# A change to a kernel

A Trainium2 kernel in raw Bass. Each change is traced through the code before it is run; then its result is given, and at the end why.

## The inputs

From the reference program:

~~~python
D_MODEL = 2048
BATCH = 1
SEQ = 256
DEPTH = 2
MIX_WIDTH = D_MODEL
EPS = 1e-6
LRU_WIDTH = MIX_WIDTH // 2
LRU_BLOCKS = 8
LRU_BLOCK_W = LRU_WIDTH // LRU_BLOCKS
CONV_W = 4
LRU_C = 8.0
MLSTM_WIDTH = MIX_WIDTH // 2
MLSTM_HEADS = 4
MLSTM_DV = MLSTM_WIDTH // MLSTM_HEADS
MLSTM_DK = MLSTM_DV // 2
MLSTM_QK = MLSTM_HEADS * MLSTM_DK
MLSTM_CHUNK = 128
AB_IN = 2 * LRU_WIDTH + 2 * MLSTM_QK + 2 * MLSTM_WIDTH + 2 * MLSTM_HEADS
SB_HEADS = 16
SB_HEAD_DIM = MIX_WIDTH // SB_HEADS
SB_BLOCK = 128
FFN_HIDDEN = ((8 * D_MODEL // 3 + 255) // 256) * 256
kernel_name = "hybrid_rglru_mlstm_stickbreaking_adaln"
_drawn_inputs = setup_inputs
def setup_inputs(seed: int = 0) -> dict:
    key = jax.random.key(seed)
    ks = jax.random.split(key, 24)
    f32 = jnp.float32
    ne, no = (DEPTH + 1) // 2, DEPTH // 2
    def nrm(k, shape, scale):
        return jax.random.normal(k, shape, f32) * scale
    u = jax.random.uniform(ks[13], (ne, LRU_WIDTH), f32, 0.9, 0.999)
    mlstm_gate_b = jnp.stack([nrm(ks[14], (ne, MLSTM_HEADS), 0.1),
                              jax.random.uniform(ks[15], (ne, MLSTM_HEADS), f32, 3.0, 6.0)], axis=1)
    return {
        "x": nrm(ks[0], (BATCH, SEQ, D_MODEL), 1.0),
        "c": nrm(ks[1], (BATCH, D_MODEL), 1.0),
        "ada_w": nrm(ks[2], (DEPTH, 2, D_MODEL, 3 * D_MODEL), 0.5 * D_MODEL ** -0.5),
        "ada_b": nrm(ks[3], (DEPTH, 2, 3 * D_MODEL), 0.02),
        "norm_g": 1.0 + nrm(ks[4], (DEPTH, 2, D_MODEL), 0.02),
        "final_g": 1.0 + nrm(ks[5], (D_MODEL,), 0.02),
        "ffn_w1": nrm(ks[6], (DEPTH, D_MODEL, FFN_HIDDEN), D_MODEL ** -0.5),
        "ffn_w3": nrm(ks[7], (DEPTH, D_MODEL, FFN_HIDDEN), D_MODEL ** -0.5),
        "ffn_w2": nrm(ks[8], (DEPTH, FFN_HIDDEN, D_MODEL), FFN_HIDDEN ** -0.5),
        "ab_w_in": nrm(ks[9], (ne, D_MODEL, AB_IN), D_MODEL ** -0.5),
        "ab_w_out": nrm(ks[10], (ne, MIX_WIDTH, D_MODEL), MIX_WIDTH ** -0.5),
        "lru_conv_w": nrm(ks[11], (ne, CONV_W, LRU_WIDTH), CONV_W ** -0.5),
        "lru_conv_b": nrm(ks[12], (ne, LRU_WIDTH), 0.02),
        "lru_gate_w": nrm(ks[16], (ne, 2, LRU_BLOCKS, LRU_BLOCK_W, LRU_BLOCK_W), LRU_BLOCK_W ** -0.5),
        "lru_gate_b": nrm(ks[17], (ne, 2, LRU_WIDTH), 0.02),
        "lru_lambda": jnp.log(u) - jnp.log1p(-u),
        "mlstm_gate_b": mlstm_gate_b,
        "mlstm_norm_g": 1.0 + nrm(ks[18], (ne, MLSTM_WIDTH), 0.02),
        "sb_w_qkv": nrm(ks[19], (no, D_MODEL, 3 * SB_HEADS * SB_HEAD_DIM), D_MODEL ** -0.5),
        "sb_w_out": nrm(ks[20], (no, SB_HEADS * SB_HEAD_DIM, D_MODEL), (SB_HEADS * SB_HEAD_DIM) ** -0.5),
    }
def setup_inputs(seed=0):
    import zlib
    import numpy as np
    out = dict(_drawn_inputs(seed))
    spreads = {}
    factors = {'norm_g': 4.498,
     'final_g': 7.544,
     'lru_conv_b': 8.0,
     'lru_gate_b': 8.0,
     'mlstm_norm_g': 27.36}
    for name, (base, spread) in spreads.items():
        noise = np.random.default_rng([zlib.crc32(name.encode()), seed]).standard_normal(out[name].shape)
        drawn = base * np.exp(spread * noise) if base else spread * noise
        out[name] = __import__('jax').numpy.asarray(drawn.astype(out[name].dtype))
    for name, factor in factors.items():
        out[name] = (out[name] * factor).astype(out[name].dtype)
    return out
~~~

## The kernel

This version passes the check below. Parts that the changes do not touch are left out, as marked.

~~~python
from contextlib import ExitStack
import concourse.bass as bass
from concourse import mybir
ALU = mybir.AluOpType
ACT = mybir.ActivationFunctionType
AX = mybir.AxisListType
F32 = mybir.dt.float32
F32R = mybir.dt.float32r
P = 128
T = 256
D = 2048
KT = D // P
FFN = 5632
FT = FFN // P
EPS = 1e-6
HM = 4
DK = 128
DV = 256
DH = 128
LT = 8
LRU_C = 8.0
GROUPS = [16, 16, 12]
CH = 4
HALF = D // 2
HK = KT // 2
NEVER = -1e30
CREDIT = 4
EARLY = 2 * KT
RSTD_STEP = 1
CONST_STEP = 3
UP = [2 * n // CH for n in GROUPS]
DOWN = KT // CH
FFN_BODIES = sum(UP) + DOWN * len(GROUPS)
# ... lines 34 to 39 left out
BODIES = FFN1 + FFN_BODIES
LAST_UPDATE = [None, OUT0, FFN0 + FFN_BODIES - DOWN, OUT1, BODIES - DOWN]
UPDATES = {"out0": 0, "down0": KT, "out1": KT * 4, "down1": KT * 5}
STORED = {"q": (0, 0, 0, 8, float(DH) ** -0.5), "k": (4, 0, 4, 8, 1.0)}
FULL = ("o", "x_branch", "y_branch")
FULL_UNITS = (2, 2, 2, 2, 2, 3, 1, 2, 1, 2, 2, 2, 1, 1, 1, 1, 1, 2, 2, 2, 2, 2, 2, 2)
FULL_PE = {0: [("gate_sums", None)], 1: [("gate_rows", None)], 3: [("head", 0)], 5: [("head", 1)], 7: [("head", 2)], 9: [("head", 3)],
           11: [("head", 4)], 12: [("lru", 0)], 13: [("head_roots", None)], 14: [("lru", 1)], 15: [("mlstm_out", None)],
           16: [("lru", 2)], 18: [("lru", 3)]}
FULL_ACT_FIRST = {11: [("head", 4)], 13: [("lru_roots", 0)], 15: [("lru_roots", 1)], 17: [("lru_roots", 2)], 18: [("lru_out", 0)],
                  19: [("lru_roots", 3), ("lru_out", 1)], 20: [("lru_out", 2), ("lru_out", 3)], 21: [("lru_out", 4)],
                  22: [("lru_out", 5)], 23: [("lru_out", 6)]}
FULL_ACT = {1: [("gate_rows", None)], 3: [("head", 0)], 5: [("head", 1)], 7: [("head", 2)], 9: [("head", 3)], 12: [("lru", 0)],
            13: [("head_roots", None)], 14: [("lru", 1)], 16: [("mlstm_low", None), ("lru", 2)], 18: [("lru", 3)],
            23: [("lru_out", 7)]}
FULL_DVE = {1: [("gate_sums", None)], 2: [("gate_rows", None)], 4: [("head", 0)], 6: [("head", 1)], 8: [("head", 2)],
# ... lines 56 to 61 left out
FULL_RING = 6
FULL_RINGED = 36
FULL_LOADS = 9
def run_stream(eng, body, between):
    def bodies(first, count, kind, pair=0, units=0, q=0, i0=0):
        with eng.Fori(0, count) as i:
            body(i + first, kind, q, i + i0, i * (units // 2) + pair, units)
    def ffn(first, layer):
        up, down = f"up{layer}", f"down{layer}"
        def group(q, pair, units):
            b = q * (UP[0] + DOWN) + first
            peel = 0 if q else 1
            if peel:
                body(b, up, q, 0, pair, units, True)
            with eng.Fori(peel, UP[0]) as i:
                body(b + i, up, q, i, i + pair, units)
            units = 0 if layer else units
            with eng.Fori(0, DOWN) as i:
                body(b + UP[0] + i, down, q, i, i + (pair + UP[0]), units)
# ... lines 81 to 120 left out
def split_lead(n, s):
    return n + (s + 2) // CH, (s + 2) % CH
def second_width(kind, s, i):
    if "short" in kind and (s < 2 or not isinstance(i, int) or i < DOWN - 1):
        return (GROUPS[2] - HK) * P
    return HALF
def full_units(slot):
    first = EARLY + sum(FULL_UNITS[:slot])
    return range(first, first + FULL_UNITS[slot])
def splits_ahead(n, s, kind, units):
    if kind in FULL:
        return split_lead(n, s)[0] == OUT0
    return units >= 0 or s < 2
def bass_trunk(nc, xT, c_row, wts, ada, ada_b, norm_g, wgate, conv, lru_w, lru_b, lam, gate_b, mnorm_g, out):
    with ExitStack() as ctx:
        def sb(name, shape, dt=F32):
            return ctx.enter_context(nc.sbuf_tensor(name, shape, dt))
        def sem(name):
            return ctx.enter_context(nc.semaphore(name))
        ps = ctx.enter_context(nc.psum_tensor("ps", [P, 8, 512], F32))
        x = sb("x", [P, KT, T])
        with nc.sbuf_tensor("hn_full", [P, KT, T], F32) as hn_full, nc.sbuf_tensor("lru_space", [P, KT, T], F32) as lru_space:
            pass
        hn = sb("hn", [P, KT, 2, T], F32R)
        with nc.sbuf_tensor("mid_space", [P, KT, 2, T], F32) as mid_space:
# ... lines 146 to 148 left out
        with nc.sbuf_tensor("adaw_more", [P, FULL_RING - 2, D], F32) as adaw_more:
            pass
        whigh = sb("whigh", [P, 4, HALF], F32R)
        wlow = sb("wlow", [P, 4, HALF], F32R)
# ... lines 153 to 155 left out
        mod = sb("mod", [P, 12 * KT])
        dots = sb("dots", [P, 8])
        gains = sb("gains", [P, 5, KT])
        slope = sb("slope", [P, KT])
        rstd = sb("rstd", [P, 2])
        warm = sb("warm", [P, 1])
        head2_squares = sb("head2_squares", [P, T])
        ones = sb("ones", [P, P])
        minus = sb("minus", [P, P])
        ident = sb("ident", [P, P])
        tri = sb("tri", [P, P])
        shut = sb("shut", [P, 2, P])
        pick = sb("pick", [P, HM, HM])
        epsb = sb("epsb", [P, 1])
        convw = sb("convw", [P, LT, 5])
        lrub = sb("lrub", [P, 2, LT])
        lamb = sb("lamb", [P, LT])
        lamt = sb("lamt", [P, 4, LT])
        lruc = sb("lruc", [P, 2, LT])
        mng = sb("mng", [P, 8])
        gb = sb("gb", [HM, 2])
        gcol = sb("gcol", [P, 2, HM])
        weight_loaded = [sem(f"weight_loaded{s}") for s in range(CH)]
        ada_loaded = [sem(f"ada_loaded{s}") for s in range(2)]
        more_loaded = [sem(f"more_loaded{s}") for s in range(FULL_RING - 2)]
        names = """c_loaded norm_consts_loaded small_loaded lru_w_loaded stored
            extra_loaded x_squared squares_added start_scaled start_ready start_done qk_summed v_summed v_stored
            high_ready low_ready halves_multiplied chunks_evicted half_added half_stored
            unit_done mod_added c_ready consts_ready pick_ready
            square_step variance_ready std_ready rstd_ready rstd_spread slope_ready scaled_ready
            hn_high_ready hn_ready final_ready
            silu_ready hidden_product hidden_high hidden_ready
            lam_abs lam_exp lam_ready
            gates_summed gate_halves gate_rows forget_abs forget_exp forget_log
            decay_rows gate_cols gate_cols_read m_scores_raw m_weights m_scored m_products m_floor_ready m_den_abs m_normed
            m_squared m_square_summed m_meansq m_roots m_rstd_rows m_rstd_spread m_gated m_out m_high
            conv_tap conv_ready lru_gates_ready lru_tanh lru_decay lru_a_ready lru_in_gated lru_root_in
            lru_roots lru_in lru_state lru_out lru_high mixer_low
                        s_scores s_abs s_exp1 s_log s_softplus s_masked s_logits s_probs
            s_out s_high s_low dve_chain pool_chain""".split()
        S = {n: sem(n) for n in names}
        x_loaded = [sem(f"x_loaded{q}") for q in range(4)]
        O, X, Y = (work[:, i:i + 8, :] for i in (8, 16, 24))
        GW, XC = lru_space[:, 0:8, :], lru_space[:, 8:16, :]
        def flat(ap):
            return ap.rearrange("p a t -> p (a t)")
        def work_tile(i):
            return flat(work[:, bass.ds(i, 1), :])
# ... lines 204 to 208 left out
        def m_square_sum(h):
            return head2_squares[:, :] if h == 2 else work[:, 30 + h, :]
        def lru_gates(n):
            return ps[:, 6 + n % 2, 0:T], ps[:, 6 + n % 2, T:2 * T]
        s_vtok = flat(work[:, 12:16, :]).rearrange("p (j n) -> p j n", j=2)
        def s_soft(w):
            return flat(work[:, 16 + 3 * w:19 + 3 * w, :]).rearrange("p (h n) -> p h n", h=2)
        def s_tmp(w):
            return flat(work[:, 22 + 3 * w:25 + 3 * w, :]).rearrange("p (h n) -> p h n", h=2)
        def row(i):
            return work[0:HM, 24 + i if i < 6 else 26 + i, :]
        gate_sum = work[0:2 * HM, 31, :]
        rstd_row = ps[:, 7, 0:T]
        squares_sum = work[:, 31, :]
        square = work[:, 32, :]
        wg = work[:, 30, 0:8 * KT].rearrange("p (k g) -> p k g", g=8)
        extra = flat(work[:, 16:24, :])
        start_squares = work[:, 0:KT, :]
        rstd_full = work[:, 31, :]
        def mod_vec(i, m=slice(0, KT)):
            return mod[:, i * KT:i * KT + KT][:, m]
        def units_count(v):
            return (v + 1) * KT
        def unit_place(u):
            slot = (u + 2) % 4
            if slot < 2:
                return adaw[:, slot, :], ada_loaded[slot], u // 4
            return raw[:, slot, :], weight_loaded[slot], u // 4
        def full_place(u):
            k = u - EARLY
            slot = k % FULL_RING if k < FULL_RINGED else k % 2
            if slot < 2:
                return adaw[:, slot, :], ada_loaded[slot], EARLY_LOADS + (k // FULL_RING if k < FULL_RINGED
                                                                          else FULL_RINGED // FULL_RING + (k - FULL_RINGED) // 2)
            return adaw_more[:, slot - 2, :], more_loaded[slot - 2], k // FULL_RING
        def start_place(k):
            slot = (k + 2) % 3
            return (extra, S["extra_loaded"]) if slot == 2 else (raw[:, slot, :], weight_loaded[slot])
        EARLY_LOADS = EARLY // 4
        START_LOADS = KT // 3
        ADA_LOADS = EARLY_LOADS + FULL_LOADS - (EARLY + sum(FULL_UNITS)) // 2
        def weight_count(n, s):
            return (n + (EARLY_LOADS if s >= 2 else START_LOADS)) * 16 + 16
        block = ctx.enter_context(nc.Block())
        @block.sync
        def _(sp):
            sp.dma_start(cact[:, :], c_row.to_broadcast([P, D])).then_inc(S["c_loaded"], 16)
            sp.dma_start(mod[:, :], ada_b).then_inc(S["norm_consts_loaded"], 16)
            sp.dma_start(gains[:, :, :], norm_g).then_inc(S["norm_consts_loaded"], 16)
            def load_unit(u):
                place, loaded, _ = full_place(u)
                k = u - EARLY
                if k < 2 or k >= FULL_RINGED + 2:
                    sp.wait_ge(S["unit_done"], u - 2 + 3)
                elif k >= FULL_RING:
                    sp.wait_ge(S["unit_done"], u - FULL_RING + 3)
                sp.dma_start(place, ada[u, :, :]).then_inc(loaded, 16)
            def full_body(n):
                for s in range(CH):
                    sp.wait_ge(S["halves_multiplied"], n * 8 + 2 * s + 2 + CREDIT)
                    sp.dma_start(raw[:, s, :], wts[n * CH + s + CH + KT, :, :]).then_inc(weight_loaded[s], 16)
                    for u in full_units(n * CH + s):
                        ahead = u + FULL_RING
                        if ahead < EARLY + FULL_RINGED + 2:
                            load_unit(ahead)
                        elif u >= EARLY + FULL_RINGED and u + 2 < EARLY + sum(FULL_UNITS):
                            load_unit(u + 2)
            def body(n, kind, q, i, pair, units, fresh=False, inner={}):
                if kind in FULL:
                    return full_body(n)
                for s in range(CH):
                    if units >= 0:
                        sp.wait_ge(S["low_ready"], n * 8 + 2 * s + 2)
                        sp.dma_start(raw[:, s, :], wts[bass.ds(n * CH + s + CH + KT, 1), :, :].rearrange("a p n -> p (a n)"))\
                          .then_inc(weight_loaded[s], 16)
                    for u in range(s * units // CH, (s + 1) * units // CH):
                        sp.wait_ge(S["unit_done"], pair * 2 + u + 1)
                        sp.dma_start(adaw[:, u % 2, :], ada[bass.ds(pair * 2 + u, 1), :, :].rearrange("a p n -> p (a n)"))\
                          .then_inc(ada_loaded[u % 2], 16)
            def between(name, c):
                if name == "prologue":
                    for k in range(KT):
                        for u in (2 * k, 2 * k + 1):
                            place, loaded, reused = unit_place(u)
                            if reused:
                                sp.wait_ge(S["unit_done"], u - 4 + 3)
                            sp.dma_start(place, ada[u, :, :]).then_inc(loaded, 16)
                        if k == 0:
                            for q in range(4):
                                sp.dma_start(x[:, 4 * q:4 * q + 4, :], xT[:, 4 * q:4 * q + 4, :]).then_inc(x_loaded[q], 16)
                        if k >= 3:
                            sp.wait_ge(S["start_done"], k - 2)
                        place, loaded = start_place(k)
                        sp.dma_start(place, wts[k, :, :]).then_inc(loaded, 16)
                    for s in range(CH):
                        if s < 2:
                            sp.wait_ge(S["start_done"], KT - 2 + s)
                        else:
                            sp.wait_ge(S["unit_done"], EARLY - 4 + (s - 2) + 3)
                        sp.dma_start(raw[:, s, :], wts[KT + s, :, :]).then_inc(weight_loaded[s], 16)
                    for u in range(EARLY, EARLY + FULL_RING):
                        load_unit(u)
                if name == "norm" and c == 4:
                    for j in range(4):
                        sp.wait_ge(S["final_ready"], 4 * j + 4)
                        sp.dma_start(out[:, 4 * j:4 * j + 4, :], x[:, 4 * j:4 * j + 4, :]).then_inc(S["stored"], 16)
                    sp.wait_ge(S["stored"], 64)
            run_stream(sp, body, between)
        @block.gpsimd
        def _(pool):
            pool.memset(ones[:, :], 1.0).then_inc(S["pool_chain"], 1)
            pool.memset(minus[:, :], -1.0).then_inc(S["pool_chain"], 1)
            pool.memset(epsb[:, :], EPS).then_inc(S["consts_ready"], 1)
            pool.memset(shut[:, :, :], NEVER).then_inc(S["pool_chain"], 1)
            pool.memset(pick[:, :, :], 0.0).then_inc(S["pool_chain"], 1)
            pool.wait_ge(S["pool_chain"], 4)
# ... lines 325 to 338 left out
                def squared(m):
                    xm = x[:, bass.ds(m, 1), :].rearrange("p a t -> p (a t)")
                    pool.wait_ge(S["chunks_evicted"], m + LAST_UPDATE[norm] * CH + 1 + CREDIT)
                    pool.wait_ge(S["square_step"], m * 2 + done + 1)
                    pool.tensor_tensor(square, xm, xm, ALU.mult).then_inc(S["square_step"], 1)
# ... lines 344 to 348 left out
            def between(name, c):
                if name == "norm":
                    squares(c)
                elif name == "scores":
                    for w in range(2):
                        pool.wait_ge(S["s_softplus"], c * 2 + w + 1)
                        for h in range(2):
                            for block in (slice(0, P), slice(T, T + P)):
                                m = s_soft(w)[:, h, block]
                                pool.affine_select(out=m, in_=m, compare_op=ALU.is_gt, fill=0.0, base=0,
                                                   pattern=[[1, P]], channel_multiplier=-1).then_inc(S["s_masked"], 1)
# ... lines 360 to 366 left out
        def _(act):
            def split(n, s, h, width=HALF):
                if h == 0:
                    act.wait_ge(weight_loaded[s], weight_count(n, s))
                if isinstance(n, int) and n == OUT0 and s < 2:
                    act.wait_ge(S["unit_done"], EARLY + FULL_RINGED + 2)
                else:
                    act.wait_ge(S["halves_multiplied"], n * 8 + 2 * s + h + 1)
                act.activation(whigh[:, (2 * s + h) % 4, 0:width], raw[:, s, h * HALF:h * HALF + width], ACT.Copy)\
                   .then_inc(S["high_ready"], 1)
            def full_body(n, kind, i):
                for s in range(CH):
# ... lines 379 to 394 left out
                    for stage in FULL_ACT.get(slot, ()):
                        between(*stage)
            def body(n, kind, q, i, pair, units, fresh=False, inner={}):
                if kind in FULL:
                    return full_body(n, kind, i)
# ... lines 400 to 416 left out
            def norm(i):
                act.wait_ge(S["consts_ready"], 5)
                act.activation(warm[:, :], epsb[:, :], ACT.Sqrt)
                act.wait_ge(S["variance_ready"], i + 1)
                act.activation(rstd[:, :], ps[:, 7, 0:2], ACT.Sqrt, scale=1.0 / D, bias=epsb[:, 0:1]).then_inc(S["std_ready"], 1)
                if i < 4:
                    for k in range(KT):
                        act.wait_ge(S["scaled_ready"], KT * (i - 1) + k + 1)
                        act.activation(hn[:, k, 0, :], work[:, k, :], ACT.Identity, bias=mod_vec(3 * i)[:, k:k + 1])\
                           .then_inc(S["hn_high_ready"], 1)
            def between(name, c):
# ... lines 428 to 434 left out
                elif name == "norm":
                    norm(c)
                elif name == "prologue":
                    for q in range(4):
                        part = slice(4 * q, 4 * q + 4)
                        act.wait_ge(x_loaded[q], 16)
                        act.activation(start_squares[:, part, :], x[:, part, :], ACT.Square).then_inc(S["x_squared"], 1)
                    act.wait_ge(S["consts_ready"], 5)
                    act.activation(warm[:, :], epsb[:, :], ACT.Sqrt)
                    act.wait_ge(S["variance_ready"], 1)
                    act.activation(rstd_full, ps[:, 7, 0:T], ACT.Sqrt, scale=1.0 / D, bias=epsb[:, 0:1]).then_inc(S["std_ready"], 1)
                    for k in range(KT):
                        if k == CONST_STEP:
                            act.wait_ge(S["lam_abs"], 1)
                            act.activation(lamt[:, 1, :], lamt[:, 0, :], ACT.Exp, scale=-1.0).then_inc(S["lam_exp"], 1)
                        act.wait_ge(S["start_scaled"], k + 1)
                        act.activation(hn_full[:, k, :], hn_full[:, k, :], ACT.Identity, bias=mod_vec(0)[:, k:k + 1])\
                           .then_inc(S["start_ready"], 1)
                    for b in range(4):
                        act.wait_ge(S["qk_summed"], b + 1)
                        act.activation(flat(work[:, 2 * b:2 * b + 2, :]), ps[:, b, :], ACT.Copy).then_inc(S["chunks_evicted"], 1)
                elif name == "gate_rows":
                    act.dma_start(flat(GW), lru_w).then_inc(S["lru_w_loaded"], 16)
                    act.wait_ge(S["forget_abs"], 1)
                    act.activation(row(2), row(1), ACT.Exp, scale=-1.0).then_inc(S["forget_exp"], 1)
                    act.wait_ge(S["forget_exp"], 1)
                    act.activation(row(2), row(2), ACT.Ln, bias=ones[0:HM, 0:1]).then_inc(S["forget_log"], 1)
                elif name == "head":
                    if c:
# ... lines 464 to 480 left out
                elif name == "mlstm_low":
                    for j in range(0, 8, 4):
                        act.wait_ge(S["m_out"], j + 4)
                        act.activation(mid[:, j:j + 4, 0, :], O[:, j:j + 4, :], ACT.Copy).then_inc(S["m_high"], 1)
                elif name == "lru":
                    act.wait_ge(S["lam_ready"], 1)
# ... lines 487 to 505 left out
                elif name == "lru_out":
                    act.wait_ge(S["lru_out"], c + 1)
                    act.activation(mid[:, 8 + c, 0, :], Y[:, c, :], ACT.Copy).then_inc(S["lru_high"], 1)
                elif name == "scores":
                    for w in range(2):
# ... lines 511 to 520 left out
                elif name in ("values", "last_values"):
                    for w in range(2):
                        act.wait_ge(S["s_out"], c * 2 + w + 1)
                        act.activation(mid[:, bass.ds(c * 4 + 2 * w, 2), 0, :],
                                       ps[:, 4 + 2 * w, :].rearrange("p (h t) -> p h t", h=2), ACT.Copy).then_inc(S["s_high"], 1)
            run_stream(act, body, between)
        @block.vector
        def _(dve):
            links = [0]
            def link(ins):
                links[0] += 1
                ins.then_inc(S["dve_chain"], 1)
                dve.wait_ge(S["dve_chain"], links[0])
            def split(n, s, h, width=HALF):
                dve.wait_ge(S["high_ready"], n * 8 + 2 * s + h + 1)
                half = (2 * s + h) % 4
                dve.tensor_tensor(wlow[:, half, 0:width], raw[:, s, h * HALF:h * HALF + width],
                                  whigh[:, half, 0:width].bitcast(F32), ALU.subtract).then_inc(S["low_ready"], 1)
            def add_unit(place, u, first):
                if u == 0 and first is not None:
                    dve.wait_ge(S["mod_added"], first)
                dve.tensor_tensor_reduce(out=place, in0=place, in1=cact[:, :], scale=1.0, scalar=0.0, op0=ALU.mult,
                                         op1=ALU.add, accum_out=dots[:, u:u + 1]).then_inc(S["unit_done"], 1)
            def add_to_mod(first, units):
                dve.wait_ge(S["unit_done"], first + units + 2)
                columns = mod[:, bass.ds(first, units)]
                dve.tensor_tensor(columns, columns, dots[:, 0:units], ALU.add).then_inc(S["mod_added"], units)
            def units_of(pair, units, s):
                for u in range(s * units // CH, (s + 1) * units // CH):
                    dve.wait_ge(ada_loaded[u % 2], (pair + (u // 2 + ADA_LOADS)) * 16 + 16)
                    add_unit(adaw[:, u % 2, :], u, pair * 2)
            def halves_sum(s):
                return ps[:, s, :].rearrange("p (h t) -> p t h", h=2)
            def sum_halves(dst, s):
                dve.tensor_reduce(dst, halves_sum(s), AX.X, ALU.add).then_inc(S["chunks_evicted"], 1)
            def update_x(n, s, kind, q, i):
                norm = {"out0": 0, "down0": 1, "out1": 2, "down1": 3}[kind]
                count = q * KT + i * CH + UPDATES[kind] + s
                m = bass.ds(i * CH + s, 1)
                gate = mod[:, bass.ds(i * CH + (s + (3 * norm + 2) * KT), 1)]
                dve.wait_ge(S["mod_added"], units_count(3 * norm + 2))
                tmp = work[:, 8 + s, :]
                xm = x[:, m, :].rearrange("p a t -> p (a t)")
                dve.scalar_tensor_tensor(tmp, ps[:, s, 0:T], gate, xm, ALU.mult, ALU.add).then_inc(S["half_added"], 1)
                dve.wait_ge(S["half_added"], count + 1)
                dve.scalar_tensor_tensor(xm, ps[:, s, T:2 * T], gate, tmp, ALU.mult, ALU.add).then_inc(S["chunks_evicted"], 1)
            def full_body(n, kind):
                first = full_units(n * CH)[0]
                def unit(u):
                    place, loaded, reused = full_place(u)
                    dve.wait_ge(loaded, reused * 16 + 16)
                    add_unit(place, u - first, first)
# ... lines 573 to 583 left out
                if n == IN0 + 5:
                    between(*FULL_DVE[24][0])
            def body(n, kind, q, i, pair, units, fresh=False, inner={}):
                if kind in FULL:
                    return full_body(n, kind)
# ... lines 589 to 652 left out
            def rstd_of(i):
                dve.wait_ge(S["std_ready"], i + 1)
                dve.reciprocal(rstd[:, :], rstd[:, :]).then_inc(S["rstd_ready"], 1)
                dve.wait_ge(S["rstd_spread"], i)
            def scaled(i, k):
                dve.scalar_tensor_tensor(work[:, k, :], x[:, k, :], slope[:, k:k + 1], rstd_row, ALU.mult, ALU.mult)\
                   .then_inc(S["scaled_ready"], 1)
            def low(i, k):
                dve.wait_ge(S["hn_high_ready"], KT * (i - 1) + k + 1)
                dve.scalar_tensor_tensor(hn[:, k, 1, :], work[:, k, :], mod_vec(3 * i)[:, k:k + 1],
                                         hn[:, k, 0, :].bitcast(F32), ALU.add, ALU.subtract).then_inc(S["hn_ready"], 1)
# ... lines 664 to 680 left out
            def between(name, c):
# ... lines 682 to 725 left out
                elif name == "gate_sums":
                    dve.wait_ge(S["gates_summed"], 1)
                    dve.tensor_copy(gate_sum, ps[0:2 * HM, 4, 0:T])\
                       .then_inc(S["gate_halves"], 1)
                elif name == "gate_rows":
                    dve.wait_ge(S["gate_rows"], 1)
                    dve.tensor_scalar(row(3), ps[0:HM, 4, 0:T], gb[:, 0:1], None, ALU.add)
                    dve.memset(row(4), 0.0)
                    link(dve.tensor_scalar(row(0), ps[0:HM, 4, T:2 * T], gb[:, 1:2], None, ALU.add))
                    dve.scalar_tensor_tensor(row(1), row(0), -1.0, row(0), ALU.mult, ALU.max).then_inc(S["forget_abs"], 1)
                    link(dve.tensor_scalar(row(0), row(0), 0.0, None, ALU.min))
                    dve.wait_ge(S["forget_log"], 1)
                    link(dve.tensor_tensor(row(0), row(0), row(2), ALU.subtract))
                    link(dve.tensor_tensor_scan(row(2), row(0), row(4), 0.0, ALU.add, ALU.add))
# ... lines 740 to 744 left out
                elif name == "head":
                    if c == 0:
                        dve.wait_ge(S["gate_cols"], 1)
                        dve.tensor_copy(gcol[:, :, :], ps[:, 6, 0:2 * HM].rearrange("p (a h) -> p a h", a=2)).then_inc(S["gate_cols_read"], 1)
                    if c:
                        dve.wait_ge(S["m_floor_ready"], c)
# ... lines 751 to 764 left out
                elif name == "gated":
                    dve.wait_ge(S["chunks_evicted"], (IN0 + 1) * CH + CH + CREDIT)
                    dve.wait_ge(S["m_normed"], HM)
                    for v in range(2):
                        o = O[:, v:8:2, :]
                        dve.scalar_tensor_tensor(o, o, 1.0, work[:, 4 * v:4 * v + 4, :], ALU.add, ALU.mult)\
                           .then_inc(S["m_gated"], 1)
                elif name == "head_roots":
                    dve.wait_ge(S["m_roots"], 1)
                    dve.reciprocal(row(6), row(6)).then_inc(S["m_rstd_rows"], 1)
                elif name == "mlstm_out":
                    dve.wait_ge(S["m_rstd_spread"], 1)
# ... lines 777 to 836 left out
        def _(pe):
# ... lines 838 to 882 left out
            def full_body(n):
                for s in range(CH):
                    pe.wait_ge(S["chunks_evicted"], n * CH + s + 1)
                    pe.wait_ge(weight_loaded[s], weight_count(n, s))
                    for k in range(KT):
                        ins = pe.matmul(ps[:, s, 0:T], raw[:, s, k * P:k * P + P], hn_full[:, k, :], start=k == 0, stop=k == KT - 1)
                    ins.then_inc(S["halves_multiplied"], 2)
                    for stage in FULL_PE.get(n * CH + s, ()):
                        between(*stage)
            def start_tile(k):
# ... lines 893 to 906 left out
                if k < KT - 1:
                    ins.then_inc(S["start_done"], 1)
            def body(n, kind, q, i, pair, units, fresh=False, inner={}):
                if kind == "vs":
                    return tokens_body(n, kind, inner)
# ... lines 912 to 917 left out
                for s in range(2 if fresh else 0, CH):
                    pe.wait_ge(S["chunks_evicted"], n * CH + s + 1)
                    for h in range(2):
                        pe.wait_ge(S["low_ready"], n * 8 + 2 * s + h + 1)
                        half = (2 * s + h) % 4
                        for k in range(min(HK, kts - h * HK)):
                            kk = h * HK + k
                            if kind[:4] == "down":
                                if kk >= kts - 4 or kk % 4 == 0:
                                    first = q * GROUPS[0] + int(kind[4]) * FT
                                    pe.wait_ge(S["hidden_ready"], first + (kk + 1 if kk >= kts - 4 else kk + 4))
                            w = slice(k * P, k * P + P)
                            if k % 2:
                                pe.matmul(ps[:, s, T:2 * T], wlow[:, half, w], src[:, kk, 0, :], start=False, stop=False,
                                          skip_group_check=True)
                            ins = pe.matmul(ps[:, s, :], whigh[:, half, w], src[:, kk, :, :], start=kk == 0, stop=kk == kts - 1,
                                            skip_group_check=True)
                            if k % 2 == 0:
                                pe.matmul(ps[:, s, T:2 * T], wlow[:, half, w], src[:, kk, 0, :], start=False, stop=False,
                                          skip_group_check=True)
                        ins.then_inc(S["halves_multiplied"], 1)
                    for stage in inner.get(s, ()):
                        between(*stage)
            def head_row(h):
                return ident[0:HM, h:h + 1].to_broadcast([HM, P])
            def between(name, c):
                if name == "start":
                    pe.sem_inc(S["halves_multiplied"], CREDIT)
                elif name == "prologue":
                    pe.wait_ge(S["consts_ready"], 5)
                    pe.wait_ge(S["squares_added"], 3)
                    for m in range(4):
                        ins = pe.matmul(ps[:, 7, 0:T], ones[:, :], start_squares[:, m, :], start=m == 0, stop=m == 3)
                    ins.then_inc(S["variance_ready"], 1)
                    for k in range(KT):
                        start_tile(k)
                elif name == "norm":
                    for last, squares in enumerate((squares_sum, square)):
                        pe.wait_ge(S["square_step"], 32 * (c - 1) + 31 + last)
                        for j in range(2):
                            ins = pe.matmul(ps[:, 7, j:j + 1], squares[:, j * P:j * P + P], ones[:, 0:1], start=last + j == 0,
                                            stop=last == 1, skip_group_check=True)
                    ins.then_inc(S["variance_ready"], 1)
                    pe.wait_ge(S["rstd_ready"], c + 1)
                    for j in range(2):
                        ins = pe.matmul(rstd_row[:, j * P:j * P + P], rstd[:, j:j + 1].to_broadcast([P, P]), ident[:, :],
                                        start=True, stop=True)
                    ins.then_inc(S["rstd_spread"], 1)
                elif name == "gate_sums":
                    pe.wait_ge(S["small_loaded"], 16 * 6)
                    pe.wait_ge(S["v_stored"], 1)
                    for k in range(KT):
                        ins = pe.matmul(ps[0:2 * HM, 4, 0:T], wg[:, k, :], hn_full[:, k, :], start=k == 0, stop=k == KT - 1)
                    ins.then_inc(S["gates_summed"], 1)
                elif name == "gate_rows":
                    pe.wait_ge(S["gate_halves"], 1)
                    for which in range(2):
                        ins = pe.matmul(ps[0:HM, 4, which * T:which * T + T], ident[0:2 * HM, HM * which:HM * which + HM], gate_sum,
                                        start=True, stop=True)
                    ins.then_inc(S["gate_rows"], 1)
                elif name == "head":
                    def causal(dst, lhs):
                        pe.matmul(dst, lhs[0], m_score[:, 0:T], start=True, stop=False, skip_group_check=True)
                        return pe.matmul(dst[:, P:T], lhs[1], m_score[:, T:T + P], start=False, stop=True, skip_group_check=True)
                    if c == 0:
                        pe.wait_ge(S["decay_rows"], 1)
                        for j in range(2):
                            ins = pe.matmul(ps[:, 6, HM * j:HM * j + HM], row(5)[:, j * P:j * P + P], ident[0:HM, 0:HM],
                                            start=True, stop=True)
                        ins.then_inc(S["gate_cols"], 1)
                        pe.wait_ge(S["chunks_evicted"], CREDIT)
                        pe.wait_ge(S["v_stored"], 4)
                    if c:
                        h = c - 1
                        pe.wait_ge(S["m_scored"], h + 1)
                        if h:
                            pe.wait_ge(S["m_normed"], h)
                        pe.matmul(ps[:, 6, 0:T], head_row(h), row(7), start=True, stop=True, skip_group_check=True)
                        causal(ps[:, 6, T:2 * T], [ones[:, :]] * 2)
                        for v in range(2):
                            col = h * DV + v * P
                            ins = causal(ps[:, 7, v * T:v * T + T], [t[:, col:col + P] for t in vtok])
                        ins.then_inc(S["m_products"], 1)
                    if c < HM:
                        h = c
                        pe.matmul(ps[:, 4, 0:T], head_row(h), row(6), start=True, stop=False, skip_group_check=True)
                        pe.matmul(ps[:, 4, 0:P], ident[:, :], shut[:, 0, :], start=False, stop=True, skip_group_check=True)
                        pe.matmul(ps[:, 4, T:T + P], head_row(h), row(6)[:, P:T], start=True, stop=False, skip_group_check=True)
                        pe.matmul(ps[:, 4, T:T + P], ident[:, :], shut[:, 0, :], start=False, stop=True, skip_group_check=True)
                        q, k = work[:, h, :], work[:, 4 + h, :]
                        pe.matmul(ps[:, 5, 0:T], k[:, 0:P], q, start=True, stop=True)
                        pe.matmul(ps[:, 5, T:T + P], k[:, P:T], q[:, P:T], start=True, stop=True).then_inc(S["m_scores_raw"], 1)
                elif name == "head_roots":
                    pe.wait_ge(S["pick_ready"], HM)
                    pe.wait_ge(S["m_square_summed"], 3)
                    for h in range(3):
                        pe.matmul(ps[0:HM, 4, 0:T], pick[:, h, :], m_square_sum(h), start=h == 0, stop=False, skip_group_check=True)
                    pe.wait_ge(S["m_squared"], 4)
                    for v in range(2):
                        ins = pe.matmul(ps[0:HM, 4, 0:T], pick[:, 3, :], m_square[:, v, :], start=False, stop=v == 1,
                                        skip_group_check=True)
                    ins.then_inc(S["m_meansq"], 1)
                elif name == "mlstm_out":
                    pe.wait_ge(S["m_rstd_rows"], 1)
                    for h in range(HM):
                        ins = pe.matmul(ps[:, 4 + h // 2, h % 2 * T:h % 2 * T + T], head_row(h), row(6), start=True, stop=True)
                    ins.then_inc(S["m_rstd_spread"], 1)
                elif name == "lru":
# ... lines 1026 to 1029 left out
                    else:
                        pe.wait_ge(S["m_normed"], HM)
                    for n in (2 * c, 2 * c + 1):
                        pe.wait_ge(S["conv_ready"], n + 1)
# ... lines 1034 to 1036 left out
                elif name == "scores":
                    pe.wait_ge(S["chunks_evicted"], (c * 3 + (IN1 + 2)) * CH + CREDIT)
                    pe.wait_ge(S["s_low"], c * 2 + 2)
                    for w in range(2):
                        for h in (2 * w, 2 * w + 1):
                            q, k = work[:, h, :], work[:, 4 + h, :]
                            pe.matmul(ps[:, 4 + h, 0:T], k[:, 0:P], q, start=True, stop=False, skip_group_check=True)
                            ins = pe.matmul(ps[:, 4 + h, T:T + P], k[:, P:T], q[:, P:T], start=False, stop=False,
                                            skip_group_check=True)
                        ins.then_inc(S["s_scores"], 1)
                elif name == "sums":
                    for w in range(2):
                        pe.wait_ge(S["s_masked"], (c * 2 + w) * 4 + 4)
                        for h in range(2):
                            z = ps[:, 4 + 2 * w + h, :]
                            soft = s_soft(w)[:, h, :]
                            pe.matmul(z[:, 0:T], tri[:, :], soft[:, 0:T], start=False, stop=False, skip_group_check=True)
                            pe.matmul(z[:, P:T], minus[:, :], soft[:, T:T + P], start=False, stop=False, skip_group_check=True)
                            pe.matmul(z[:, T:T + P], tri[:, :], soft[:, T:T + P], start=False, stop=False, skip_group_check=True)
                            for block in (slice(0, P), slice(T, T + P)):
                                ins = pe.matmul(z[:, block], ident[:, :], shut[:, 1, :], start=False, stop=True, skip_group_check=True)
                        ins.then_inc(S["s_logits"], 1)
                elif name == "values":
                    pe.wait_ge(S["chunks_evicted"], (c * 3 + (IN1 + 3)) * CH + CREDIT)
                    for w in range(2):
                        pe.wait_ge(S["s_probs"], c * 2 + w + 1)
                        for h in range(2):
                            dst = ps[:, 4 + 2 * w, h * T:h * T + T]
                            probs = s_tmp(w)[:, h, :]
                            col = (2 * w + h) * P
                            pe.matmul(dst, s_vtok[:, 0, col:col + P], probs[:, 0:T], start=True, stop=False, skip_group_check=True)
                            ins = pe.matmul(dst[:, P:T], s_vtok[:, 1, col:col + P], probs[:, T:T + P], start=False, stop=True,
                                            skip_group_check=True)
                        ins.then_inc(S["s_out"], 1)
            run_stream(pe, body, between)
def kernel(x, c, ada_w, ada_b, norm_g, final_g, ffn_w1, ffn_w3, ffn_w2, ab_w_in, ab_w_out, lru_conv_w, lru_conv_b,
           lru_gate_w, lru_gate_b, lru_lambda, mlstm_gate_b, mlstm_norm_g, sb_w_qkv, sb_w_out):
    import numpy as np
    import concourse.bacc as bacc
    from concourse.bass_utils import run_bass_kernel_spmd as run
    def chunks(w):
        k, n = w.shape
        return w.reshape(k // P, P, n // P, P).transpose(2, 1, 0, 3).reshape(n // P, P, k)
# ... lines 1080 to 1083 left out
    def put(c):
        wts[at[0]:at[0] + c.shape[0], :, :c.shape[2]] = c
        at[0] += c.shape[0]
    def put_ffn(layer):
        first = 0
        for n in GROUPS:
            cols = slice(first * P, (first + n) * P)
            put(np.stack([chunks(w1[layer][:, cols]), chunks(w3[layer][:, cols])], axis=1).reshape(2 * n, P, D))
            put(chunks(w2[layer][cols]))
            first += n
    def token_chunks(w):
        k, n = w.shape
        return w.reshape(k // 512, 4, P, n // 512, 512).transpose(3, 0, 2, 1, 4).reshape(n * k // (P * D), P, D)
# ... lines 1097 to 1108 left out
    def cols(a, lead):
        a = np.asarray(a).reshape(lead, -1, P)
        return np.ascontiguousarray(a.transpose(2, 0, 1))
    ada = ada_w.reshape(4, D, 3 * D).transpose(0, 2, 1).reshape(12, KT, P, D)
    data = {
        "xT": np.ascontiguousarray(x[0].T.reshape(KT, P, T).transpose(1, 0, 2)),
        "c_row": np.asarray(c).reshape(1, D),
        "wts": wts,
        "ada": np.concatenate([ada[:2].transpose(1, 0, 2, 3).reshape(2 * KT, P, D), ada[2:].reshape(10 * KT, P, D)]),
        "ada_b": cols(ada_b, 1)[:, 0, :],
# ... lines 1119 to 1127 left out
    data = {name: np.ascontiguousarray(a) for name, a in data.items()}
    nc = bacc.Bacc("TRN2", target_bir_lowering=False, num_devices=1)
    args = {name: nc.dram_tensor(name + "_dram", a.shape, mybir.dt.from_np(a.dtype), kind="ExternalInput").ap()
            for name, a in data.items()}
    out = nc.dram_tensor("out_dram", (P, KT, T), F32, kind="ExternalOutput").ap()
# ... lines 1133 to 1136 left out
~~~

## The check

Each version is built for the chip and then run in the instruction-level simulator with its race detector on. The run must end, and the outputs must be finite and agree with the reference within bounds. A version can fail by a data race, a semaphore race, a deadlock, NaN or inf, wrong values, a read of memory that it has not written, or a refusal by the build. The simulator fills memory that was never written with NaN and refuses most reads of bytes that still belong to an earlier tile.

## Change 1, to the kernel above

~~~diff
--- before.py
+++ after.py
@@ -162,9 +162,11 @@
         head2_squares = sb("head2_squares", [P, T])
         ones = sb("ones", [P, P])
         minus = sb("minus", [P, P])
-        ident = sb("ident", [P, P])
+        with nc.sbuf_tensor("ident", [P, P], F32) as ident, nc.sbuf_tensor("shut", [P, 2, P], F32) as shut:
+            pass
+        ident_r = sb("ident_r", [P, P], F32R)
+        shut_r = sb("shut_r", [P, 2, P], F32R)
         tri = sb("tri", [P, P])
-        shut = sb("shut", [P, 2, P])
         pick = sb("pick", [P, HM, HM])
         epsb = sb("epsb", [P, 1])
         convw = sb("convw", [P, LT, 5])
@@ -186,7 +188,7 @@
             hn_high_ready hn_ready final_ready
             silu_ready hidden_product hidden_high hidden_ready
             lam_abs lam_exp lam_ready
-            gates_summed gate_halves gate_rows forget_abs forget_exp forget_log
+            masks_ready gates_summed gate_halves gate_rows forget_abs forget_exp forget_log
             decay_rows gate_cols gate_cols_read m_scores_raw m_weights m_scored m_products m_floor_ready m_den_abs m_normed
             m_squared m_square_summed m_meansq m_roots m_rstd_rows m_rstd_spread m_gated m_out m_high
             conv_tap conv_ready lru_gates_ready lru_tanh lru_decay lru_a_ready lru_in_gated lru_root_in
@@ -221,6 +223,11 @@
         rstd_row = ps[:, 7, 0:T]
         squares_sum = work[:, 31, :]
         square = work[:, 32, :]
+        ident_f = ident_r[:, :].bitcast(F32)
+        def masked_blocks(b):
+            return ps[:, b, :].rearrange("p (a t) -> p a t", a=2)[:, :, 0:P]
+        def mask(j):
+            return shut_r[:, j:j + 1, :].to_broadcast([P, 2, P])
         wg = work[:, 30, 0:8 * KT].rearrange("p (k g) -> p k g", g=8)
         extra = flat(work[:, 16:24, :])
         start_squares = work[:, 0:KT, :]
@@ -441,6 +448,8 @@
                         act.activation(start_squares[:, part, :], x[:, part, :], ACT.Square).then_inc(S["x_squared"], 1)
                     act.wait_ge(S["consts_ready"], 5)
                     act.activation(warm[:, :], epsb[:, :], ACT.Sqrt)
+                    act.activation(ident_r[:, :], ident[:, :], ACT.Copy).then_inc(S["masks_ready"], 1)
+                    act.activation(shut_r[:, :, :], shut[:, :, :], ACT.Copy).then_inc(S["masks_ready"], 1)
                     act.wait_ge(S["variance_ready"], 1)
                     act.activation(rstd_full, ps[:, 7, 0:T], ACT.Sqrt, scale=1.0 / D, bias=epsb[:, 0:1]).then_inc(S["std_ready"], 1)
                     for k in range(KT):
@@ -939,7 +948,7 @@
                     for stage in inner.get(s, ()):
                         between(*stage)
             def head_row(h):
-                return ident[0:HM, h:h + 1].to_broadcast([HM, P])
+                return ident_f[0:HM, h:h + 1].to_broadcast([HM, P])
             def between(name, c):
                 if name == "start":
                     pe.sem_inc(S["halves_multiplied"], CREDIT)
@@ -960,11 +969,12 @@
                     ins.then_inc(S["variance_ready"], 1)
                     pe.wait_ge(S["rstd_ready"], c + 1)
                     for j in range(2):
-                        ins = pe.matmul(rstd_row[:, j * P:j * P + P], rstd[:, j:j + 1].to_broadcast([P, P]), ident[:, :],
+                        ins = pe.matmul(rstd_row[:, j * P:j * P + P], rstd[:, j:j + 1].to_broadcast([P, P]), ident_f,
                                         start=True, stop=True)
                     ins.then_inc(S["rstd_spread"], 1)
                 elif name == "gate_sums":
                     pe.wait_ge(S["small_loaded"], 16 * 6)
+                    pe.wait_ge(S["masks_ready"], 2)
                     pe.wait_ge(S["v_stored"], 1)
                     for k in range(KT):
                         ins = pe.matmul(ps[0:2 * HM, 4, 0:T], wg[:, k, :], hn_full[:, k, :], start=k == 0, stop=k == KT - 1)
@@ -972,7 +982,7 @@
                 elif name == "gate_rows":
                     pe.wait_ge(S["gate_halves"], 1)
                     for which in range(2):
-                        ins = pe.matmul(ps[0:HM, 4, which * T:which * T + T], ident[0:2 * HM, HM * which:HM * which + HM], gate_sum,
+                        ins = pe.matmul(ps[0:HM, 4, which * T:which * T + T], ident_f[0:2 * HM, HM * which:HM * which + HM], gate_sum,
                                         start=True, stop=True)
                     ins.then_inc(S["gate_rows"], 1)
                 elif name == "head":
@@ -982,7 +992,7 @@
                     if c == 0:
                         pe.wait_ge(S["decay_rows"], 1)
                         for j in range(2):
-                            ins = pe.matmul(ps[:, 6, HM * j:HM * j + HM], row(5)[:, j * P:j * P + P], ident[0:HM, 0:HM],
+                            ins = pe.matmul(ps[:, 6, HM * j:HM * j + HM], row(5)[:, j * P:j * P + P], ident_f[0:HM, 0:HM],
                                             start=True, stop=True)
                         ins.then_inc(S["gate_cols"], 1)
                         pe.wait_ge(S["chunks_evicted"], CREDIT)
@@ -1001,9 +1011,8 @@
                     if c < HM:
                         h = c
                         pe.matmul(ps[:, 4, 0:T], head_row(h), row(6), start=True, stop=False, skip_group_check=True)
-                        pe.matmul(ps[:, 4, 0:P], ident[:, :], shut[:, 0, :], start=False, stop=True, skip_group_check=True)
-                        pe.matmul(ps[:, 4, T:T + P], head_row(h), row(6)[:, P:T], start=True, stop=False, skip_group_check=True)
-                        pe.matmul(ps[:, 4, T:T + P], ident[:, :], shut[:, 0, :], start=False, stop=True, skip_group_check=True)
+                        pe.matmul(ps[:, 4, T:T + P], head_row(h), row(6)[:, P:T], start=False, stop=False, skip_group_check=True)
+                        pe.matmul(masked_blocks(4), ident_r[:, :], mask(0), start=False, stop=True, skip_group_check=True)
                         q, k = work[:, h, :], work[:, 4 + h, :]
                         pe.matmul(ps[:, 5, 0:T], k[:, 0:P], q, start=True, stop=True)
                         pe.matmul(ps[:, 5, T:T + P], k[:, P:T], q[:, P:T], start=True, stop=True).then_inc(S["m_scores_raw"], 1)
@@ -1053,8 +1062,8 @@
                             pe.matmul(z[:, 0:T], tri[:, :], soft[:, 0:T], start=False, stop=False, skip_group_check=True)
                             pe.matmul(z[:, P:T], minus[:, :], soft[:, T:T + P], start=False, stop=False, skip_group_check=True)
                             pe.matmul(z[:, T:T + P], tri[:, :], soft[:, T:T + P], start=False, stop=False, skip_group_check=True)
-                            for block in (slice(0, P), slice(T, T + P)):
-                                ins = pe.matmul(z[:, block], ident[:, :], shut[:, 1, :], start=False, stop=True, skip_group_check=True)
+                            ins = pe.matmul(masked_blocks(4 + 2 * w + h), ident_r[:, :], mask(1), start=False, stop=True,
+                                            skip_group_check=True)
                         ins.then_inc(S["s_logits"], 1)
                 elif name == "values":
                     pe.wait_ge(S["chunks_evicted"], (c * 3 + (IN1 + 3)) * CH + CREDIT)
~~~

### Trace

1. The diff, hunk by hunk.
 - Allocation: `ident` [P,P] and `shut` [P,2,P] are opened and closed at once. `ident_r` and `shut_r`, both F32R, are then opened, and `shut` no longer sits after `tri`.
 - Names: one semaphore, `masks_ready`.
 - Helpers: `ident_f` (F32 view of `ident_r`), `masked_blocks(b)` (two 128-column blocks of a bank), and `mask(j)` (a broadcast mask).
 - ACT prologue: two Copy activations, each incrementing `masks_ready`.
 - PE `head_row`, `norm`, `gate_rows`, and `head` with c == 0: `ident` becomes `ident_f`.
 - PE `gate_sums`: a wait for `masks_ready` at 2.
 - PE `head`, bank 4: four matmuls become three, and the second `start=True` becomes `start=False`.
 - PE `sums`, banks 4 to 7: two mask matmuls per head become one.

2. Addresses. `ident` takes 128*4 = 512 B per partition and `shut` takes 2*128*4 = 1024 B. After both are released, `ident_r` takes 512 B and `shut_r` 1024 B in the same order. Each new tensor therefore lies exactly on its source if the allocator reuses released space in order. That reuse already carries data in this kernel: `hn_full` and `lru_space` are opened together and released, then `hn` of 16*2*256*4 = 32768 B covers their 16384 + 16384 B. `tri` comes after `ident_r` and `shut_r`, so it overlaps neither. The total is unchanged: 512 + 512 + 1024 before, and 1536 + 512 after.

3. Could a Copy destroy input that it has yet to read? `act.activation(ident_r[:, :], ident[:, :], ACT.Copy)` has identical start, step and width on both sides, so each element is read before its own word is replaced. The second Copy covers `shut` only, and its bytes are disjoint from the first. Both end up with F32R written by an engine instruction whose output dtype is F32R, just as `whigh` is produced. The values 1.0, 0.0 and NEVER survive: 1 and 0 are exact, and a rounded -1e30 is still enormous and finite.

4. Are the sources written before ACT reads them? The lines around the pool constants are partly left out. Printed are `epsb ... .then_inc(S["consts_ready"], 1)` and memsets of `ones`, `minus`, `shut` and `pick` bringing `pool_chain` to 4. A wait for 5 leaves four further constants, which fits `ident`, `tri` and the two planes of `shut`. ACT issues the copies after `act.wait_ge(S["consts_ready"], 5)`. PE also takes `consts_ready` 5 as its only gate for constants before it read `ident` and `shut`. The count agrees with full production, although the selects themselves are not printed.

5. Could PE read the bytes while ACT writes them? In the prologue PE prints only `ones` against `start_squares`; `start_tile` is partly left out and its operands cannot be settled. The first printed users are in `gate_rows`, slot 1. `gate_sums` is at slot 0 of `FULL_PE`, and there `pe.wait_ge(S["masks_ready"], 2)` precedes everything later in PE program order. Then come `head` at slots 3, 5, 7, 9 and 11, `mlstm_out` at 15, `norm` from 1 to 4, and `sums` in the second mixer, all behind that wait. The semaphore receives exactly two increments, both from ACT, so the value 2 means that both copies have completed. No later write to these bytes is printed.

6. Does the new wait deadlock? ACT reaches the copies after `x_loaded[q]` and `consts_ready`. The x loads are issued at k == 0 of the SP prologue, before the waits on `start_done`. The copies stand before `act.wait_ge(S["variance_ready"], 1)`, so they need nothing from PE. The wait in `gate_sums` is therefore met long before. The closing line is the position of the copies ahead of that variance wait.

7. Semaphore supply. The printed names plus the 14 in lists come to well below 256, the count the Trainium skill gives for a NeuronCore in its overview page. One more fits.

8. Accumulation bits in `head`, bank 4. For h = 0 the first matmul has `start=True` on columns 0:256, all 128 output partitions. By the Trainium skill's PSUM page it clears the bits of the whole bank in those quadrants and sets them for 0:256. The second writes 256:384 with `start=False`: the bits are clear, so it overwrites. Would stale data of the previous head be added instead? No, since the same head's first matmul cleared the entire bank. The third has output `ps[:, 4, :]` seen as [P,2,256], cut to [:,:,0:128], that is columns 0:128 and 256:384. All those bits are set, so each gets the mask added. Columns 128:256 keep the unmasked decay, as before. The same holds at h = 3.
 The old second `start=True` cleared the bits of 0:256 after its sums were complete. Removing it loses nothing, since the same head's first matmul cleared the entire bank. The readers' gate `m_scores_raw` is still on the last bank 5 matmul, issued after these.

9. `sums`. For w = 0, h = 0, z is bank 4; for w = 1, h = 1 it is bank 4 + 2 + 1 = 7. The old blocks were 0:128 and 256:384, the same as `masked_blocks(4 + 2 * w + h)`. The `scores` stage starts 0:256 with `start=True` and 256:384 with `start=False`, so all target bits are set and the mask adds. `ins` is now the single mask matmul of h = 1, the last instruction issued for w, and `ins.then_inc(S["s_logits"], 1)` still gives one increment per w. `mask(1)` supplies plane 1 twice, which matches the old operand for both blocks.

10. Operand legality. The mask matmul has both operands F32R, K = 128, M = 128, and 2*128 = 256 output columns in one bank, under 512. The shape [P,2,P] of `mask(j)` matches the output. The middle step is 0 on a read operand and the partition step is one row, so dim 0 alone names partitions. A three-dimensional F32R moving operand already exists as `src[:, kk, :, :]`. A strided output costs speed; the PSUM page says any non-contiguous access slows matmuls, not that it is wrong. Could mixing F32 and F32R matmuls in one accumulation be refused? Each instruction pairs equal dtypes and writes F32 into PSUM; the Trainium skill does not say more. It notes only that float32r forces the column group while the bits follow written quadrants, here all four.

11. `ident_f` users. `ident_f[0:HM, h:h + 1].to_broadcast([HM, P])`, `ident_f[0:2 * HM, ...]` and `ident_f[0:HM, 0:HM]` slice an AP of shape [P,P] with a same-width bitcast, so indices are unchanged. Each partner (`row(6)`, `row(7)`, `gate_sum`, `row(5)`, `rstd`) is F32, hence these pairs stay F32 by F32. `bitcast(F32)` on an F32R slice is already used for `whigh`.

12. Numbers. Products are 1.0 * mask plus zeros times -1e30, which are zeros and never NaN, since no infinity enters. Unmasked positions get an exact 0. Masked ones stay near -1e30, and their exponential is 0 as before.

13. Weighing. No fault follows from printed lines. The riskiest access is the in-place rewrite of the identity and mask bytes against PE reads; `pe.wait_ge(S["masks_ready"], 2)` in `gate_sums` closes it for every printed reader. The remaining doubt is an unseen early reader and the builder's view of the broadcast F32R operand. The forecast is a pass.

Verdict before the run: it passes the check (chance of passing: 87 in 100).

### Result

The version passed the check. It also gave the right result on a Trainium2 chip.

## Why change 1 passed

A near version read memory that it had not written, or went out of bounds:

~~~text
RuntimeError: Attempt to read data for sbuf tensor ident (id: 28) accessed memory that's potentially conflicting with
  - ident_r (line 137, 
~~~

From that version to this one:

~~~diff
--- before.py
+++ after.py
@@ -224,4 +224,5 @@
         squares_sum = work[:, 31, :]
         square = work[:, 32, :]
+        ident_f = ident_r[:, :].bitcast(F32)
         def masked_blocks(b):
             return ps[:, b, :].rearrange("p (a t) -> p a t", a=2)[:, :, 0:P]
@@ -948,5 +949,5 @@
                         between(*stage)
             def head_row(h):
-                return ident[0:HM, h:h + 1].to_broadcast([HM, P])
+                return ident_f[0:HM, h:h + 1].to_broadcast([HM, P])
             def between(name, c):
                 if name == "start":
@@ -969,5 +970,5 @@
                     pe.wait_ge(S["rstd_ready"], c + 1)
                     for j in range(2):
-                        ins = pe.matmul(rstd_row[:, j * P:j * P + P], rstd[:, j:j + 1].to_broadcast([P, P]), ident[:, :],
+                        ins = pe.matmul(rstd_row[:, j * P:j * P + P], rstd[:, j:j + 1].to_broadcast([P, P]), ident_f,
                                         start=True, stop=True)
                     ins.then_inc(S["rstd_spread"], 1)
@@ -982,5 +983,5 @@
                     pe.wait_ge(S["gate_halves"], 1)
                     for which in range(2):
-                        ins = pe.matmul(ps[0:HM, 4, which * T:which * T + T], ident[0:2 * HM, HM * which:HM * which + HM], gate_sum,
+                        ins = pe.matmul(ps[0:HM, 4, which * T:which * T + T], ident_f[0:2 * HM, HM * which:HM * which + HM], gate_sum,
                                         start=True, stop=True)
                     ins.then_inc(S["gate_rows"], 1)
@@ -992,5 +993,5 @@
                         pe.wait_ge(S["decay_rows"], 1)
                         for j in range(2):
-                            ins = pe.matmul(ps[:, 6, HM * j:HM * j + HM], row(5)[:, j * P:j * P + P], ident[0:HM, 0:HM],
+                            ins = pe.matmul(ps[:, 6, HM * j:HM * j + HM], row(5)[:, j * P:j * P + P], ident_f[0:HM, 0:HM],
                                             start=True, stop=True)
                         ins.then_inc(S["gate_cols"], 1)
@@ -1011,5 +1012,5 @@
                         h = c
                         pe.matmul(ps[:, 4, 0:T], head_row(h), row(6), start=True, stop=False, skip_group_check=True)
-                        pe.matmul(ps[:, 4, T:T + P], head_row(h), row(6)[:, P:T], start=True, stop=False, skip_group_check=True)
+                        pe.matmul(ps[:, 4, T:T + P], head_row(h), row(6)[:, P:T], start=False, stop=False, skip_group_check=True)
                         pe.matmul(masked_blocks(4), ident_r[:, :], mask(0), start=False, stop=True, skip_group_check=True)
                         q, k = work[:, h, :], work[:, 4 + h, :]
~~~

The easiest break is a read through the old name. `ident` is released before `ident_r` is allocated, and the message shows that the simulator treats their bytes as conflicting. After `act.activation(ident_r[:, :], ident[:, :], ACT.Copy)` those bytes belong to `ident_r`. In the passing version every printed PE use of the identity goes through `ident_r`, or through `ident_f = ident_r[:, :].bitcast(F32)`, a view of the new owner.

The near version kept `ident` in `head_row`, in the `norm` spread and in the `gate_rows` and `gate_cols` matmuls. It also kept `start=True` on the second bank 4 matmul of `head`, a separate fault that cannot give this message. The message names exactly this: a read of `ident` conflicting with `ident_r`. It does not name the instruction. The first such printed read in PE order is likely `gate_rows` at slot 1, after `pe.wait_ge(S["masks_ready"], 2)` in `gate_sums`. That wait puts the read after the copies, so ordering does not help: the name is stale. The rule comes from the message and the check's text.

The Copy itself reads `ident` before its own output takes the bytes, and `shut` is copied to `shut_r` the same way.

On the chip the near version's bytes would hold the copied identity, whose 0 and 1 should be unchanged, so that stale name alone would likely be harmless there (not run). The kept `start=True` would not be: it clears the written-bits of the whole bank, so the combined mask matmul would overwrite columns 0:128 with the mask instead of adding it to the decay.

The trace in hindsight. The forecast was right. Steps 2 and 5 came closest: the overlay at the same bytes, and `pe.wait_ge(S["masks_ready"], 2)` ahead of the printed users. Step 11 checked shapes and dtypes of `ident_f` but never said that the old name would be refused after the copy, which is what the near version shows. Step 13 therefore closes ordering, not ownership. Step 8 says truly that removing the second `start=True` loses nothing, but not that the removal is required once both blocks are masked by one later matmul.

Step 2's "if the allocator reuses released space in order" is supported for `ident` and `ident_r` by the message; for `shut` it remains likely. Step 4 guesses which constants make up the four other increments, and step 5 leaves `start_tile` open. The pass settles the builder doubts of step 10 about the broadcast F32R operand and the mixed accumulation.

To carry over. When a raw tensor is released and a new one is allocated over its bytes and written, check that every later read of bytes that now belong to the new one uses the new name or a bitcast of it, even where the stored values are the same and a semaphore orders the read.
